# A change to a kernel

A Trainium2 kernel in Tile. Each change is traced through the code before it is run; then its result is given, and at the end why.

## The inputs

From the reference program:

~~~python
D_MODEL = 1024
BATCH = 1
SEQ = 512
DEPTH = 1
HEAD_DIM = 64
DIL_GROUPS = ((128, 1), (512, 4), (2048, 16))
DIL_HEADS = 4
DIL_WIDTH = len(DIL_GROUPS) * DIL_HEADS * HEAD_DIM
DIL_OUT = DIL_HEADS * HEAD_DIM
SWA_Q_HEADS = 16
SWA_KV_HEADS = 2
SWA_REP = SWA_Q_HEADS // SWA_KV_HEADS
SWA_WINDOW = 128
SWA_Q_WIDTH = SWA_Q_HEADS * HEAD_DIM
SWA_KV_WIDTH = SWA_KV_HEADS * HEAD_DIM
N_ALIBI_HEADS = SWA_Q_HEADS + len(DIL_GROUPS) * DIL_HEADS
ATTN_BLOCK = 128
SPLIT_SIZES = (DIL_WIDTH, DIL_WIDTH, DIL_WIDTH, SWA_Q_WIDTH, SWA_KV_WIDTH, SWA_KV_WIDTH, D_MODEL, D_MODEL)
SPLIT_POINTS = tuple(sum(SPLIT_SIZES[:i + 1]) for i in range(len(SPLIT_SIZES) - 1))
IN_COLS = sum(SPLIT_SIZES)
N_EXPERTS = 32
TOP_K = 4
D_FF = 1024
SWIGLU_LIMIT = 7.0
SWIGLU_ALPHA = 1.702
MOE_BLOCK = 128
LN_EPS = 1e-5
DEEPNORM_ALPHA = (2 * DEPTH) ** 0.25
DEEPNORM_BETA = (8 * DEPTH) ** -0.25
NEG_INF = -1e30
kernel_name = "hybrid_dilated_swa_sink_moe_deepnorm"
def setup_inputs(seed: int = 0) -> dict:
    key = jax.random.key(seed)
    ks = jax.random.split(key, 20)
    f32 = jnp.float32
    beta = DEEPNORM_BETA
    col_scale = jnp.concatenate([
        jnp.ones((2 * DIL_WIDTH,), f32), jnp.full((DIL_WIDTH,), beta, f32),
        jnp.ones((SWA_Q_WIDTH + SWA_KV_WIDTH,), f32), jnp.full((SWA_KV_WIDTH,), beta, f32),
        jnp.ones((2 * D_MODEL,), f32)])
    nrm = lambda k, shape: jax.random.normal(k, shape, f32)
    return {
        "x": nrm(ks[0], (BATCH, SEQ, D_MODEL)),
        "w_in": nrm(ks[1], (DEPTH, D_MODEL, IN_COLS)) * (D_MODEL ** -0.5) * col_scale,
        "sinks": 0.5 * nrm(ks[2], (DEPTH, SWA_Q_HEADS)),
        "w_proj_a": nrm(ks[3], (DEPTH, DIL_OUT, D_MODEL)) * (DIL_OUT ** -0.5),
        "w_proj_b": nrm(ks[4], (DEPTH, SWA_Q_WIDTH, D_MODEL)) * (SWA_Q_WIDTH ** -0.5),
        "w_out": nrm(ks[5], (DEPTH, D_MODEL, D_MODEL)) * (D_MODEL ** -0.5) * beta,
        "ln1_g": 1.0 + 0.05 * nrm(ks[6], (DEPTH, D_MODEL)),
        "ln1_b": 0.02 * nrm(ks[7], (DEPTH, D_MODEL)),
        "router_w": nrm(ks[8], (DEPTH, D_MODEL, N_EXPERTS)) * (D_MODEL ** -0.5),
        "router_b": 0.01 * nrm(ks[9], (DEPTH, N_EXPERTS)),
        "w_gate": nrm(ks[10], (DEPTH, N_EXPERTS, D_MODEL, D_FF)) * (D_MODEL ** -0.5),
        "b_gate": 0.02 * nrm(ks[11], (DEPTH, N_EXPERTS, D_FF)),
        "w_up": nrm(ks[12], (DEPTH, N_EXPERTS, D_MODEL, D_FF)) * (D_MODEL ** -0.5),
        "b_up": 0.02 * nrm(ks[13], (DEPTH, N_EXPERTS, D_FF)),
        "w_down": nrm(ks[14], (DEPTH, N_EXPERTS, D_FF, D_MODEL)) * (D_FF ** -0.5) * beta,
        "b_down": 0.02 * nrm(ks[15], (DEPTH, N_EXPERTS, D_MODEL)),
        "ln2_g": 1.0 + 0.05 * nrm(ks[16], (DEPTH, D_MODEL)),
        "ln2_b": 0.02 * nrm(ks[17], (DEPTH, D_MODEL)),
    }
def setup_inputs(seed=0):
    import zlib
    import numpy as np
    out = dict(_drawn_inputs(seed))
    spreads = {}
    factors = {'sinks': 5.587,
     'router_b': 2.882,
     'b_gate': 8.0,
     'b_up': 8.0,
     'b_down': 6.411,
     'ln2_b': 2.881}
    for name, (base, spread) in spreads.items():
        noise = np.random.default_rng([zlib.crc32(name.encode()), seed]).standard_normal(out[name].shape)
        drawn = base * np.exp(spread * noise) if base else spread * noise
        out[name] = __import__('jax').numpy.asarray(drawn.astype(out[name].dtype))
    for name, factor in factors.items():
        out[name] = (out[name] * factor).astype(out[name].dtype)
    return out
~~~

## The kernel

This version passes the check below. Parts that the changes do not touch are left out, as marked.

~~~python
from contextlib import nullcontext
import numpy as np
import concourse.bass as bass
import concourse.tile as tile
from concourse import mybir
F32 = mybir.dt.float32
F32R = mybir.dt.float32r
BF16 = mybir.dt.bfloat16
U32 = mybir.dt.uint32
I32 = mybir.dt.int32
AF = mybir.ActivationFunctionType
ALU = mybir.AluOpType
AX = mybir.AxisListType
PSUM = bass.MemoryType.PSUM
DRAM = bass.MemoryType.DRAM
P = 128
S = 512
D = 1024
KT = D // P
NE = 32
FIXED, BIG = 2, 18
R, R_SMALL = 96, 64
NT = S // P
NB_MAX = -(-(S - R_SMALL) // R)
W = 2048
ALPHA = 2.0 ** 0.25
EPS = 1e-5
FAR = 1e34
def _turns():
    big, small = list(range(FIXED, BIG)), list(range(BIG, NE))
    turns = list(range(FIXED)) + small[:2]
    middle, end = small[2:-3], small[-3:]
    for i, r in enumerate(big):
        turns += middle[i * len(middle) // len(big):(i + 1) * len(middle) // len(big)] + [r]
    return turns + end
TURNS = _turns()
SLOPES = [float(np.exp2(np.float32(-8.0) * np.float32(h) / np.float32(28))) for h in range(1, 29)]
C_ID, C_IOTA, C_COL, C_TOK = 0, 128, 256, 264
C_DST, C_GO = 272, 276
C_W = 280
M_DIL, M_SWA, M_D4, M_D16 = 0, 384, 768, 896
M_W = 1024
def decoder_kernel(tc, d):
    nc = tc.nc
    V, A, G, T = nc.vector, nc.scalar, nc.gpsimd, nc.tensor
    def mm(out, lhsT, rhs, start, stop, pos=None):
        if pos is None:
            T.matmul(out, lhsT, rhs, start=start, stop=stop)
        else:
            T.matmul(out, lhsT, rhs, start=start, stop=stop, tile_position=pos)
    cst = tc.alloc_tile_pool(name="cst", bufs=1, side="left")
    C = cst.tile([P, C_W], F32, name="C")
    ident = C[:, C_ID:C_ID + P]
    ring_a = tc.alloc_tile_pool(name="ring_a", bufs=4, side="left")
    spl = tc.alloc_tile_pool(name="spl", bufs=3, side="left")
    rt = tc.alloc_tile_pool(name="rt", bufs=1, side="left")
    last = {"load": None}
    def load_chunk(src, n, name):
        t = ring_a.tile([P, W], F32, name=name, tag="w")
        nc.sync.dma_start(t[:, :n], src[:, :n])
        return t
    turns = []
    def load_chunks(src, c0, n, name, ordered=True):
        out = []
        while len(out) < n:
            left = n - len(out)
            turn = turns.pop(next(i for i, (_, size) in enumerate(turns) if size <= left))
            turns.append(turn)
            pool, size = turn
            c = c0 + len(out)
            t = pool.tile([P, size * W], F32, name=f"{name}{c}", tag="w" if size == 1 else "v")
            with tc.issue_after(last["load"].ins) if ordered and last["load"] else nullcontext():
                last["load"] = nc.sync.dma_start(t, src[:, c * W:(c + size) * W])
            out += [[t[:, (2 * i + h) * 1024:(2 * i + h + 1) * 1024] for h in range(2)] for i in range(size)]
        return out
    def free_tiles(n):
        found = []
        while len(found) < n:
            pool, size = turn = turns.pop(0)
            turns.append(turn)
            t = pool.tile([P, size * W], F32, name=f"free{len(found)}", tag="w" if size == 1 else "v")
            found += [t[:, i * W:(i + 1) * W] for i in range(size)]
        return found[:n]
    def split_tiles(name):
        t = spl.tile([P, W], F32, name="w" + name, tag="w").bitcast(F32R)
        return t[:, :1024], t[:, 1024:]
    def split(src, n, name):
        wh, wl = split_tiles(name)
        A.copy(wh[:, :n], src)
        V.tensor_tensor(wl[:, :n], src, wh[:, :n], op=ALU.subtract)
        return wh, wl
    psA = tc.alloc_tile_pool(name="psA", bufs=2, space=PSUM)
    psS = tc.alloc_tile_pool(name="psS", bufs=2, space=PSUM)
    psT = tc.alloc_tile_pool(name="psT", bufs=2, space=PSUM)
    psO = tc.alloc_tile_pool(name="psO", bufs=2, space=PSUM)
    p_out = tc.alloc_tile_pool(name="p_out", bufs=1, side="right")
    p_x = tc.alloc_tile_pool(name="p_x", bufs=1, side="right")
    p_att = tc.alloc_tile_pool(name="p_att", bufs=1, side="right")
    warm = p_att.tile([P, S], BF16, name="warm")
    V.memset(warm, 0.0)
    A.copy(warm[:1, :8], warm[:1, :8])
    ps = psO.tile([P, S], F32, name="ps_warm", tag="o")
    for n in range(8):
        mm(ps, warm[:, :P], warm, True, True)
    oT_h = [p_out.tile([P, S], F32R, name=f"oTh{c}") for c in range(10)]
    oT_l = [p_out.tile([P, S], F32R, name=f"oTl{c}") for c in range(10)]
    xh = [p_x.tile([P, 2, S], F32R, name=f"xh{k}") for k in range(4)]
    xl = [p_x.tile([P, 2, S], F32R, name=f"xl{k}") for k in range(4)]
    def xs(part, k):
        return (xh if part == 0 else xl)[k // 2][:, k % 2, :]
    COMBOS = ((0, 0), (1, 0), (0, 1))
    def proj_tile(halves, col, ps):
        n = 0
        for hf in range(2):
            for kk in range(4):
                k = hf * 4 + kk
                for xp, wp in COMBOS:
                    w = halves[hf][wp].rearrange("p (k c) -> p k c", k=4)[:, kk, col * P:(col + 1) * P]
                    mm(ps, w, xs(xp, k), n == 0, n == 23)
                    n += 1
    def w_in_chunk(i):
        ch = load_chunk(d["w_in"][i], 2048, f"win{i}")
        return [split(ch[:, hf * 1024:(hf + 1) * 1024], 1024, f"in{i}_{hf}") for hf in range(2)]
    def first_chunk():
        ch = ring_a.tile([P, 2048], F32, name="win0", tag="w")
        halves = [split_tiles(f"in0_{hf}") for hf in range(2)]
        x_in = [ring_a.tile([P, 2048], F32, name=f"x{c}", tag="w") for c in range(2)]
        for k in range(0, KT, 2):
            x3 = x_in[k // 4][:, k % 4 * S:(k % 4 + 2) * S].rearrange("p (k s) -> p k s", k=2)
            ws = slice(k * 256, (k + 2) * 256)
            hs = slice(k % 4 * 256, (k % 4 + 2) * 256)
            nc.sync.dma_start(ch[:, ws], d["w_in"][0][:, ws])
            nc.sync.dma_start(x3, d["xT"][k // 2].rearrange("p (k s) -> p k s", k=2))
            wh, wl = halves[k // 4]
            A.copy(wh[:, hs], ch[:, ws])
            V.tensor_tensor(wl[:, hs], ch[:, ws], wh[:, hs], op=ALU.subtract)
            A.copy(xh[k // 2], x3)
            V.tensor_tensor(xl[k // 2], x3, xh[k // 2], op=ALU.subtract)
        return halves
    def qk_tile(halves, col, scale, name):
        ps = psA.tile([P, S], F32, name="ps" + name, tag="acc")
        proj_tile(halves, col, ps)
        t = p_att.tile([P, S], F32, name=name, tag="qk", bufs=10)
        A.mul(t, ps, scale)
        return t
    def tok_ap(row, g, j):
        if g == 0:
            return row[:, j * P:(j + 1) * P]
        return row.rearrange("p (i r) -> p r i", r=4)[:, j, :]
    vdil = [p_att.tile([P, NT, 256], F32, name=f"vd{g}") for g in range(3)]
    def turned_values(vT, g, out):
        ps = psT.tile([P, S], F32, name=f"vps{vT.name}", tag="t")
        for t in range(NT):
            T.transpose(ps[:, t * P:(t + 1) * P], tok_ap(vT, g, t), ident)
        A.copy(out, ps.rearrange("p (t c) -> p t c", t=NT))
    def dil_values(g):
        halves = w_in_chunk(3 + g)
        for c in range(2):
            turned_values(qk_tile(halves, c, 1.0, f"vT{g}{c}"), g, vdil[g][:, :, c * P:(c + 1) * P])
    DBLK = [(0, j, kb) for j in range(NT) for kb in (j - 1, j) if kb >= 0]
    DBLK += [(1, j, j) for j in range(NT)] + [(2, j, j) for j in range(NT)]
    def pcol(g, j, kb):
        if g == 0:
            return j * 256 + (kb - j + 1) * 128
        return 1024 + (g - 1) * 512 + j * 128
    def evac_out(ps, c):
        A.copy(oT_h[c], ps)
        V.tensor_tensor(oT_l[c], ps, oT_h[c], op=ALU.subtract)
    def dil_pair(p, qk):
        st = [p_att.tile([P, NT, 4], F32, name=f"dst{p}{g}", tag=f"dst{g}", bufs=2) for g in range(3)]
        probs = [p_att.tile([P, 2048], F32, name=f"pd{p}_{hh}", tag="probs", bufs=2) for hh in range(2)]
        for g in range(3):
            q, k = qk[g]
            for js in (((0, 1), (2, 3)) if g == 0 else ((0, 1, 2, 3),)):
                banks = [psS.tile([P, S], F32, name=f"sd{p}{hh}{g}{js[0]}", tag="s") for hh in range(2)]
                for n, j in enumerate(js):
                    for hh in range(2):
                        hs = slice(64 * hh, 64 * hh + 64)
                        if g == 0:
                            lo = max(j - 1, 0) * P
                            w = (j + 1) * P - lo
                            c0 = n * 256 + 256 - w
                            mm(banks[hh][:, c0:c0 + w], q[hs, j * P:(j + 1) * P], k[hs, lo:lo + w], True, True,
                               (64 * hh, 0))
                        else:
                            mm(banks[hh][:, j * P:(j + 1) * P], tok_ap(q[hs, :], g, j), tok_ap(k[hs, :], g, j), True,
                               True, (64 * hh, 0))
                for hh in range(2):
                    sl = SLOPES[16 + 4 * g + 2 * p + hh]
                    ps, pr = banks[hh], probs[hh]
                    if g == 0 and js[0] == 0:
                        V.scalar_tensor_tensor(pr[:, 128:512], masks[:, M_DIL:M_DIL + 384], sl,
                                               ps[:, 128:512], op0=ALU.mult, op1=ALU.add)
                        V.tensor_reduce(st[0][:, 0, hh:hh + 1], pr[:, 128:256], axis=AX.X, op=ALU.max, negate=True)
                        V.tensor_reduce(st[0][:, 1, hh:hh + 1], pr[:, 256:512], axis=AX.X, op=ALU.max, negate=True)
                    elif g == 0:
                        dst = pr[:, 512:1024].rearrange("p (b k) -> p b k", b=2)
                        V.scalar_tensor_tensor(
                            dst, masks[:, None, M_DIL + 128:M_DIL + 384].broadcast_to([P, 2, 256]), sl,
                            ps.rearrange("p (b k) -> p b k", b=2), op0=ALU.mult, op1=ALU.add)
                        V.tensor_reduce(st[0][:, 2:4, hh], dst, axis=AX.X, op=ALU.max, negate=True)
                    else:
                        m0 = M_D4 if g == 1 else M_D16
                        c0 = 1024 + (g - 1) * 512
                        dst = pr[:, c0:c0 + 512].rearrange("p (b k) -> p b k", b=4)
                        V.scalar_tensor_tensor(
                            dst, masks[:, None, m0:m0 + P].broadcast_to([P, 4, P]), sl,
                            ps.rearrange("p (b k) -> p b k", b=4), op0=ALU.mult, op1=ALU.add)
                        V.tensor_reduce(st[g][:, :, hh], dst, axis=AX.X, op=ALU.max, negate=True)
                    for j in js:
                        kb0 = max(j - 1, 0) if g == 0 else j
                        c0, c1 = pcol(g, j, kb0), pcol(g, j, j) + P
                        A.activation(pr[:, c0:c1], pr[:, c0:c1], AF.Exp, bias=st[g][:, j, hh:hh + 1],
                                     accum_out=st[g][:, j, 2 + hh:3 + hh])
        def reordered(src, n, to_dilated, name):
            ps = psO.tile([P, S], F32, name=f"rr{name}{p}", tag="o")
            for j in range(NT):
                T.transpose(tok_ap(ps[:n, :], 0 if to_dilated else 1, j), src[:, j, :], ident)
            row = p_att.tile([4, S], F32, name=f"row{name}{p}", tag="row")
            V.tensor_copy(row[:n], ps[:n, :])
            ps = psO.tile([P, S], F32, name=f"rc{name}{p}", tag="o")
            for j in range(NT):
                T.transpose(ps[:, j * n:(j + 1) * n], tok_ap(row[:n, :], 1 if to_dilated else 0, j), ident[:n, :n])
            return ps
        s0 = reordered(st[0], 4, True, "s")
        st0 = p_att.tile([P, NT, 4], F32, name=f"st0{p}", tag="st0")
        V.tensor_copy(st0, s0[:, :16].rearrange("p (j c) -> p j c", j=NT))
        sts = [st0, st[1], st[2]]
        z = p_att.tile([P, NT, 2], F32, name=f"z{p}", tag="z")
        tmp = p_att.tile([P, NT, 2], F32, name=f"ztmp{p}", tag="ztmp")
        fw = [p_att.tile([P, NT, 2], F32, name=f"fw{p}{g}", tag=f"fw{g}") for g in range(3)]
# ... lines 232 to 245 left out
        po = psO.tile([P, S], F32, name=f"po{p}", tag="o")
# ... lines 247 to 254 left out
        def values(b0, blks, turned):
            for n, (g, j, kb) in enumerate(blks):
                for hh in range(2):
                    mm(tok_ap(po[64 * hh:64 * hh + 64, :], g, j),
                       vdil[g][:, kb, (2 * p + hh) * 64:(2 * p + hh) * 64 + 64],
                       turned[hh][:, n * P:(n + 1) * P], b0 + n == 0, b0 + n == 14, (0, 64 * hh))
        for b0 in range(0, 15, 4):
            blks = DBLK[b0:b0 + 4]
            turned = []
            for hh in range(2):
                pt = psT.tile([P, S], F32, name=f"ptp{p}{hh}{b0}", tag="t")
# ... lines 266 to 268 left out
                pts = p_att.tile([P, S], F32, name=f"pts{p}{hh}{b0}", tag="pts", bufs=4)
                A.copy(pts[:, :len(blks) * P], pt[:, :len(blks) * P])
                turned.append(pts)
            todo.append((b0, blks, turned))
            if len(todo) > 1:
                values(*todo.pop(0))
        values(*todo[0])
        evac_out(po, p)
    def dil_qk(p, base):
        qk = []
        for g in range(3):
            halves = w_in_chunk(base + g) if base + g else first_chunk()
            qk.append((qk_tile(halves, 0, 0.125, f"q{p}{g}"), qk_tile(halves, 1, 1.0, f"k{p}{g}")))
        return qk
    qk0 = dil_qk(0, 0)
    masks = p_att.tile([P, M_W], F32, name="masks")
    nc.sync.dma_start(masks, d["masks"])
    nc.sync.dma_start(C, d["consts"])
    sink_bc = p_att.tile([P, 16], F32, name="sink_bc")
    nc.sync.dma_start(sink_bc, d["sinks"].partition_broadcast(P))
    nsink = p_att.tile([P, 16], F32, name="nsink")
# ... lines 290 to 298 left out
    vswa = p_att.tile([P, NT, P], F32, name="vswa")
    turned_values(vT, 0, vswa)
    def swa_probs(i, q):
        nm = p_att.tile([P, 2, NT], F32, name=f"snm{i}", tag="snm", bufs=2)
        den = p_att.tile([P, 2, NT], F32, name=f"sden{i}", tag="sden", bufs=2)
        es = p_att.tile([P, 2, NT], F32, name=f"ses{i}", tag="ses", bufs=2)
        pr = p_att.tile([P, 2048], F32, name=f"pb{i}", tag="probs", bufs=2)
        pr4 = pr.rearrange("p (h j k) -> p h j k", h=2, j=NT)
        for js in ((0, 1), (2, 3)):
            banks = [psS.tile([P, S], F32, name=f"ss{i}{js[0]}{hh}", tag="s") for hh in range(2)]
# ... lines 309 to 340 left out
    def swa_values(i, pr4, den):
        po = psO.tile([P, S], F32, name=f"pob{i}", tag="o")
        turned = []
        def values(j):
            kbs = [j] if j == 0 else [j - 1, j]
            for n, kb in enumerate(kbs):
                for hh in range(2):
                    c0 = (hh * len(kbs) + n) * P
                    mm(po[64 * hh:64 * hh + 64, j * P:(j + 1) * P], vswa[:, kb, 64 * hh:64 * hh + 64],
                       turned[j][:, c0:c0 + P], kb == kbs[0], kb == j, (0, 64 * hh))
        for j in range(NT):
# ... lines 352 to 356 left out
            pt = psT.tile([P, S], F32, name=f"ptb{i}{j}", tag="t")
# ... lines 358 to 363 left out
            pts = p_att.tile([P, S], F32, name=f"ptsb{i}{j}", tag="pts", bufs=4)
            A.copy(pts[:, :n * P], pt[:, :n * P])
            turned.append(pts)
            if j >= 2:
                values(j - 2)
# ... lines 369 to 382 left out
    ring_b = tc.alloc_tile_pool(name="ring_b", bufs=1, side="left")
    ring_m = tc.alloc_tile_pool(name="ring_m", bufs=2, side="left")
    merged = [ring_m.tile([P, 8, S], F32R, name=f"merged{c}", tag="v") for c in range(2)]
    mh = [merged[c // 4][:, c % 4, :] for c in range(KT)]
    ml = [merged[c // 4][:, 4 + c % 4, :] for c in range(KT)]
    p_gate = tc.alloc_tile_pool(name="p_gate", bufs=2, side="left")
    bh = rt.tile([96, 3072], BF16, name="bh")
    for c in range(6):
        cs = slice(c * 512, (c + 1) * 512)
        bt = p_gate.tile([96, 512], F32, name=f"bt{c}", tag="bt", bufs=1)
# ... lines 393 to 400 left out
    for dt in range(KT):
        halves = w_in_chunk(14 + dt)
        sg = []
        for n in range(2):
            ps = psA.tile([P, S], F32, name=f"psg{dt}{n}", tag="acc")
            proj_tile(halves, n, ps)
            s = p_gate.tile([P, S], F32, name=f"sg{dt}{n}", tag=f"sg{n}")
            A.activation(s, ps, AF.Sigmoid)
            sg.append(s)
        ch = load_chunk(d["w_proj"][dt], 1280, f"wpj{dt}")
        parts = [split(ch[:, hf * 640:(hf + 1) * 640], 640, f"pj{dt}_{hf}") for hf in range(2)]
        for n, cs in enumerate((range(0, 2), range(2, 10))):
            ps = psS.tile([P, S], F32, name=f"psp{dt}{n}", tag="s")
# ... lines 414 to 425 left out
    ring_c = tc.alloc_tile_pool(name="ring_c", bufs=1, side="right")
    ring_e = tc.alloc_tile_pool(name="ring_e", bufs=2, side="right")
    dpool = tc.alloc_tile_pool(name="dp", bufs=1, space=DRAM)
    y_dram = dpool.tile([S + P, D], F32, name="y_dram")
    acc_dram = dpool.tile([S + P, D], F32, name="acc_dram")
    mo1 = tc.alloc_tile_pool(name="mo1", bufs=1, side="right")
    p_y = tc.alloc_tile_pool(name="p_y", bufs=1, side="right")
    p_ln = tc.alloc_tile_pool(name="p_ln", bufs=1, side="left")
    g1 = p_ln.tile([P, D], F32, name="g1")
    b1 = p_ln.tile([P, D], F32, name="b1")
    rw = p_ln.tile([P, KT, NE], F32, name="rw")
    rb = p_ln.tile([P, NE], F32, name="rb")
    yT_tiles = [[mo1.tile([P, 4, P], F32, name=f"yTb{n}{h}", tag=("xg0", "ys0")[h], bufs=2) for h in range(2)]
                for n in range(2)]
    r_tiles = [p_y.tile([P, D], F32, name=f"r{t}") for t in range(NT)]
# ... lines 441 to 446 left out
    ubf = p_ln.tile([P, P], BF16, name="ubf")
    V.tensor_scalar(ubf, C[:, C_IOTA:C_IOTA + P], C[:, C_COL:C_COL + 1], None, op0=ALU.is_gt)
    obf = p_ln.tile([P, P], BF16, name="obf")
    G.memset(obf, 1.0)
    maskb = p_ln.tile([P, NT, NE], BF16, name="maskb")
    pos1 = rt.tile([P, NT, NE], F32, name="pos1")
    cnt = rt.tile([P, NE], F32, name="cnt")
    gat = rt.tile([P, NT, NE], F32, name="gat")
    known = rt.tile([P, NT, 2], BF16, name="known")
    G.tensor_copy(known[:, :, 0], C[:, C_TOK:C_TOK + NT])
    G.memset(known[:, :, 1], 1.0)
    def norm_stats(r, sums, sq, eps, pool, name):
        nmu = pool.tile([P, 1], F32, name="nmu" + name, tag="nmu", bufs=2)
        rs = pool.tile([P, 1], F32, name="rs" + name, tag="rs", bufs=2)
        V.tensor_scalar(nmu, sums[:, 0:1], sums[:, 1:2], -1.0 / D, op0=ALU.add, op1=ALU.mult)
        A.activation(sq, r, AF.Square, bias=nmu, accum_out=rs)
        A.activation(rs, rs, AF.Sqrt, bias=eps, scale=1.0 / D)
        V.reciprocal(rs, rs)
        return nmu, rs
    for pool in (psO, psT, psS, psA):
        pool.release()
    psM = tc.alloc_tile_pool(name="psM", bufs=1, space=PSUM, reuse_waits="tile")
    psA = tc.alloc_tile_pool(name="psA2", bufs=2, space=PSUM, reuse_waits="tile")
    psT = tc.alloc_tile_pool(name="psT2", bufs=2, space=PSUM, reuse_waits="tile")
    banks = [(psT, "t"), (psT, "t"), (psA, "acc"), (psA, "acc"), (psM, "m0"), (psM, "m1"), (psM, "m2"), (psM, "m3")]
    mix = [[banks[2 * t + n][0].tile([P, S], F32, name=f"mx{t}{n}", tag=banks[2 * t + n][1]) for n in range(2)]
           for t in range(NT)]
    def mix_step(t, k, w, ns=(0, 1)):
        for xp, wp in COMBOS:
            for n in ns:
                mm(mix[t][n], (mh if xp == 0 else ml)[k][:, t * P:(t + 1) * P], w[wp][:, n * 512:(n + 1) * 512],
                   k == 0 and (xp, wp) == (0, 0), k == KT - 1 and (xp, wp) == (0, 1))
    def norm_tile(t):
        y = r_tiles[t]
        yT = yT_tiles[t % 2]
        sums = p_ln.tile([P, 2], F32, name=f"sums{t}", tag="sums", bufs=2)
# ... lines 483 to 500 left out
        for n in range(2):
            pt = psT.tile([P, S], F32, name=f"yTp{t}{n}", tag="t")
# ... lines 503 to 506 left out
    def small(shape, name, tp, dt=F32, pool=rt):
        return pool.tile([P] + shape, dt, name=f"{name}{tp}", tag=name, bufs=2 if pool is rt else 1)
    def scratch(name, n):
        return mo.tile([P, S], F32, name=name, tag="t0h")[:, :n]
    def choose(oh, if8):
        V.tensor_tensor(oh, C[:, None, None, C_IOTA:C_IOTA + NE].broadcast_to([P, 2, 4, NE]),
                        if8[:, :, 0:4, None].broadcast_to([P, 2, 4, NE]), op=ALU.is_equal)
    def logits(pl, t, yT):
        for k in range(KT):
            mm(pl[:, t % 2 * NE:(t % 2 + 1) * NE], yT[k // 4][:, k % 4, :], rw[:, k, :], k == 0, k == KT - 1)
    def route_places(tp, pl):
# ... lines 518 to 531 left out
        pp = psA.tile([P, S], F32, name=f"pp{tp}", tag="acc")
# ... lines 533 to 552 left out
    def info_of(name, weight, pool):
        info = pool.tile([P, NT, 5], BF16, name=f"info{name}", tag="info", bufs=2)
        rest = pool.tile([P, NT], F32, name=f"rest{name}", tag="rest", bufs=2)
        V.tensor_copy(info[:, :, :2], known)
        src = weight
        for n in range(3):
            V.tensor_copy(info[:, :, 2 + n], src)
            if n < 2:
                V.tensor_tensor(rest, src, info[:, :, 2 + n], op=ALU.subtract)
                src = rest
        return info
    def w_out_splits(c):
        ch = load_chunk(d["w_out"][c], 2048, f"wo{c}")
        return [split(ch[:, kk * 1024:(kk + 1) * 1024], 1024, f"wo{c}{kk}") for kk in range(2)]
# ... lines 567 to 575 left out
    for t in range(NT):
# ... lines 577 to 580 left out
        if t % 2 == 0:
            pl = psA.tile([P, S], F32, name=f"pl{t}", tag="acc")
        logits(pl, t, yT)
        if t % 2:
            picks.append(route_places(t // 2, pl))
    pc = psA.tile([P, S], F32, name="pc", tag="acc")
    for t in range(NT):
# ... lines 588 to 593 left out
    BLOCKS = ((0, 2, y_half, acc_half), (1, 4, y_quarter, acc_quarter))
    def slots(name, n_blocks, place, which, info, pool, tag):
        out = []
        pms = []
        for n, pieces, table, _ in BLOCKS[:n_blocks]:
            oh = mo1.tile([P, NT, P], BF16, name=f"oh{n}{name}", tag=f"oh{n}", bufs=2)
# ... lines 600 to 604 left out
            pm = pool.tile([P, S], F32, name=f"pm{n}{name}", tag=tag)
            for t in range(NT):
                mm(pm[:, :info.shape[2]], oh[:, t, :], info[:, t, :], t == 0, t == NT - 1)
            dst = mo1.tile([P, 1], F32, name=f"dst{n}{name}", tag=f"dst{n}", bufs=2)
            ix = mo1.tile([P, 1], U32, name=f"ix{n}{name}", tag=f"ix{n}", bufs=4)
# ... lines 610 to 613 left out
            x = mo1.tile([P, w], F32, name=f"xg{n}{name}", tag=f"xg{n}", bufs=2)
            G.indirect_dma_start(out=x, out_offset=None, in_=table,
                                 in_offset=bass.IndirectOffsetOnAxis(ap=ix[:, 0:1], axis=0))
            out.append((x, ix, oh))
            pms.append(pm)
        sel = mo1.tile([96, 64], BF16, name=f"sel{name}", tag="sel", bufs=3)
        V.tensor_scalar(sel, C[:96, C_COL + 3:C_COL + 4].to_broadcast([96, 64]), which, None, op0=ALU.is_equal)
        return out, sel, pms
    def weight_of(name, n, pm):
        sw = mo1.tile([P, 1], F32, name=f"sw{n}{name}", tag=f"sw{n}", bufs=4)
        V.tensor_reduce(sw, pm, axis=AX.X, op=ALU.add)
        return sw
    def late_weights(e, state, info, pool, tag):
        sws = []
        for n in range(2):
            pm = pool.tile([P, S], F32, name=f"pw{n}{e}", tag=tag)
            for t in range(NT):
                mm(pm[:, :3], state[0][n][2][:, t, :], info[:, t, 2:], t == 0, t == NT - 1)
            sws.append(weight_of(e, n, pm[:, :3]))
        return sws
    def all_slots(name, n_blocks, place, which, weight, pool, tag):
        state = slots(name, n_blocks, place, which, info_of(name, weight, mo1), pool, tag)
        return state, [weight_of(name, n, state[2][n][:, 2:5]) for n in range(n_blocks)]
    def picked_columns(name, one):
        cols = []
        for what, src in (("place", pos1), ("weight", gat)):
            prod = mo1.tile([P, NT, NE], F32, name=f"{what}_of{name}", tag="prod", bufs=2)
            V.tensor_tensor(prod, src, one[:, None, :].broadcast_to([P, NT, NE]), op=ALU.mult)
            col = mo1.tile([P, NT], F32, name=f"{what}{name}", tag=what, bufs=2)
            V.tensor_reduce(col, prod, axis=AX.X, op=ALU.add)
            cols.append(col)
        return cols
    states, sws = {}, {}
# ... lines 647 to 650 left out
    psX = tc.alloc_tile_pool(name="psX", bufs=3, space=PSUM, reuse_waits="tile")
    psD = tc.alloc_tile_pool(name="psD", bufs=1, space=PSUM, reuse_waits="tile")
    psG = tc.alloc_tile_pool(name="psG", bufs=1, space=PSUM, reuse_waits="tile")
    mo = tc.alloc_tile_pool(name="mo", bufs=1, side="left", reuse_waits="tile")
    def transposed(n, src, name):
        pieces, tiles = (2, 4) if n == 0 else (4, 2)
        pt = psX.tile([P, S], F32, name=f"pt{name}", tag="t")[:, :tiles * P]
        for b in range(tiles):
            T.transpose(pt[:, b * P:(b + 1) * P], src[:, b * P:(b + 1) * P], ident)
        t = mo.tile([P, tiles, pieces, P // pieces], F32, name="t" + name, tag=f"t{n}{name[0]}")
        A.copy(t, pt.rearrange("p (b h s) -> p b h s", b=tiles, h=pieces))
        return t
    def rows_of_x(state, name):
        return [transposed(n, block[0], f"x{n}{name}") for n, block in enumerate(state[0])]
    def add_rows(ys, state):
        for n, pieces, _, acc in BLOCKS[:len(ys)]:
            G.indirect_dma_start(out=acc, out_offset=bass.IndirectOffsetOnAxis(ap=state[0][n][1][:, 0:1], axis=0),
                                 in_=ys[n], in_offset=None, compute_op=ALU.add)
    def packed_mm(n, out, lhsT, rhs, start, stop):
        pieces = 2 if n == 0 else 4
        m, w = P // pieces, D // pieces
        for h in range(pieces):
            last["mm"] = T.matmul(out[m * h:m * h + m, :], lhsT, rhs[:, h * w:(h + 1) * w], start=start, stop=stop,
                                  tile_position=(0, m * h), skip_group_check=True)
    def ffn(e, src, state, sw, xt, midway=None, next_rows=None):
        sel = state[1]
        n_blocks = len(state[0])
        chunks = load_chunks(src, 0, 8, f"we{e}_", e != "o")
        pg = [[psG.tile([P, S], F32, name=f"pga{e}{n}", tag=f"a{n}") for n in range(2)]]
        pd = [psD.tile([P, S], F32, name=f"pda{e}", tag="a")]
        if n_blocks > 1:
            pgB = psG.tile([P, S], F32, name=f"pgb{e}", tag="b")
            pg.append([pgB[:, :256], pgB[:, 256:]])
            pd.append(psD.tile([P, S], F32, name=f"pdb{e}", tag="b")[:, :256])
        def biases(n):
            for g in range(2):
                packed_mm(n, pg[n][g], sel[:, :64 if n == 0 else 32], bh[:, g * D:(g + 1) * D], n == 0 or g == 0, False)
        def products(n, g, ks=range(KT)):
            tiles = 4 if n == 0 else 2
            for k in ks:
                packed_mm(n, pg[n][g], xt[n][:, k % tiles, k // tiles, :], chunks[4 * g + k // 2][k % 2],
                          False, k == KT - 1)
        def gate_of(n):
            gt = pg[n][0]
            V.tensor_scalar(gt, gt, 7.0, None, op0=ALU.min)
            A.activation(gt, gt, AF.Gelu_apprx_sigmoid)
        def gated(n):
            gt, up = pg[n]
            h = mo.tile([P, 512 if n == 0 else 256], F32, name=f"up{n}{e}", tag=f"up{n}")
            V.tensor_scalar(h, up, 7.0, -7.0, op0=ALU.min, op1=ALU.max)
            V.scalar_tensor_tensor(h, h, 1.0, gt, op0=ALU.add, op1=ALU.mult)
            return h
        def down(n, ht, downs):
            slots_n, tiles = (64, 4) if n == 0 else (32, 2)
            packed_mm(n, pd[n], sel[:, :slots_n], bh[:, 2 * D:], True, False)
            for k in range(KT):
                packed_mm(n, pd[n], ht[:, k % tiles, k // tiles, :],
                          downs[k // 2][k % 2], False, k == KT - 1)
        def ys_of(n):
            y = mo1.tile([P, 512 if n == 0 else 256], F32, name=f"ys{n}{e}", tag=f"ys{n}", bufs=2)
            A.mul(y, pd[n], sw()[n])
            return y
        step = 4 if e == 0 else KT
        biases(0)
        for g in range(2):
            for k0 in range(0, KT, step):
                with tc.issue_after(last["mm"].ins):
                    products(0, g, range(k0, k0 + step))
                if n_blocks > 1:
                    with tc.issue_after(last["mm"].ins):
                        if (g, k0) == (0, 0):
                            biases(1)
                        products(1, g, range(k0, k0 + step))
            if g == 0:
                gate_of(0)
            else:
                hA = gated(0)
        if n_blocks > 1:
            gate_of(1)
            hB = gated(1)
        with tc.issue_after(last["mm"].ins):
            if n_blocks > 1:
                htA = transposed(0, hA, f"h0{e}")
            if midway is not None:
                midway()
            if n_blocks == 1:
                if next_rows is not None:
                    next_rows()
                htA = transposed(0, hA, f"h0{e}")
            downs = load_chunks(src, 8, 4, f"we{e}_", e != "o")
            down(0, htA, downs)
        if n_blocks > 1:
            with tc.issue_after(last["mm"].ins):
                htB = transposed(1, hB, f"h1{e}")
                if next_rows is not None:
                    next_rows()
                down(1, htB, downs)
        return [ys_of(n) for n in range(n_blocks)]
    xts = {0: rows_of_x(states[0], 0)}
    rank = rt.tile([P, NE], F32, name="rank")
    order = rt.tile([P, NE], F32, name="order")
    order_i = rt.tile([1, NE], I32, name="order_i")
    def rank_experts():
        key = mo.tile([P, NE], F32, name="key")
        table = mo.tile([P, NE, NE], BF16, name="table", tag="t0h")
        by = lambda a, other: (a[:, None, :] if other else a[:, :, None]).broadcast_to([P, NE, NE])
        number = C[:, C_IOTA:C_IOTA + NE]
        V.scalar_tensor_tensor(key, cnt, float(NE), number, op0=ALU.mult, op1=ALU.subtract)
        V.tensor_scalar(key[:, :FIXED], number[:, :FIXED], -1.0, float(NE * (S + 1)), op0=ALU.mult, op1=ALU.add)
        V.tensor_tensor(table, by(key, True), by(key, False), op=ALU.is_gt)
        V.tensor_reduce(rank, table, axis=AX.X, op=ALU.add)
        V.tensor_tensor(table, by(rank, True), by(number, False), op=ALU.is_equal)
        V.tensor_tensor(table, table, by(number, True), op=ALU.mult)
        V.tensor_reduce(order, table, axis=AX.X, op=ALU.add)
        V.tensor_copy(order_i, order[0:1])
    G.dma_start(acc_dram[(NT - 1) * P:S, :], r_tiles[NT - 1])
    rank_experts()
    for tp in range(2):
        route_weights(tp, *picks[tp])
    first_info = [info_of(e, gat[:, :, e], mo1) for e in range(FIXED)]
    p_y.release()
    ring_d = tc.alloc_tile_pool(name="ring_d", bufs=1, side="right", reuse_waits="tile")
    turns += [(ring_b, 2), (ring_b, 1), (ring_e, 2), (ring_e, 2), (ring_c, 1)] + [(ring_a, 1)] * 4
    turns += [(ring_m, 2)] * 2 + [(ring_d, 2)] + [(spl, 1)] * 3
    ln2 = []
    def ln2_rows():
        row, out = free_tiles(2)
        ones = mo.tile([1, P], F32, name="ones")
        G.memset(ones, 1.0)
        nc.sync.dma_start(row[:1, :D], d["ln2_g"][None, :])
        nc.sync.dma_start(row[:1, D:], d["ln2_b"][None, :])
        for n in range(4):
            cs = slice(n * 512, (n + 1) * 512)
            ps = (psG, psD)[n % 2].tile([P, S], F32, name=f"psl{n}", tag="b")
            mm(ps, ones, row[:1, cs], True, True)
            A.copy(out[:, cs], ps)
        ln2.extend((out[:, :D], out[:, D:]))
    def expert(i):
        def midway():
            if i == 0:
                for e in range(FIXED):
                    sws[e] = late_weights(e, states[e], first_info[e], psX, "t")
            if i == NE - 1:
                ln2_rows()
            if i + 2 < NE:
                r = TURNS[i + 2]
                one = mo1.tile([P, NE], F32, name=f"one{i + 2}", tag="one", bufs=2)
                V.tensor_scalar(one, rank, float(r), None, op0=ALU.is_equal)
                place, weight = picked_columns(i + 2, one)
                states[i + 2], sws[i + 2] = all_slots(i + 2, 2 if r < BIG else 1, place[:, :, None],
                                                      order[:96, r:r + 1], weight, psX, "t")
        def next_rows():
            if i + 1 < NE:
                xts[i + 1] = rows_of_x(states[i + 1], i + 1)
        if i < FIXED:
            src = d["w_exp"][i]
        else:
            with tc.issue_after(last["load"].ins):
                er = nc.values_load(order_i[:, TURNS[i]:TURNS[i] + 1], engines=[mybir.EngineType.SP], min_val=0,
                                    max_val=NE - 1)
            src = d["w_exp"][bass.ds(er, 1)][0]
        return ffn(i, src, states[i], lambda: sws[i], xts.pop(i), midway, next_rows)
    with tc.issue_after(last["yT"].ins), tc.issue_after(last["place"].ins):
        add_rows(expert(0), states[0])
    for i in range(1, NE - 1):
        add_rows(expert(i), states[i])
    ys_last, = expert(NE - 1)
    free = free_tiles(3)
    goes = free[0][:, :S]
    to = mo.tile([P, 1], F32, name="to")
    to_t = mo.tile([P, NT], F32, name="to_t")
    V.tensor_copy(to, states[NE - 1][0][0][1])
    V.tensor_scalar(to, to, C[:, C_GO:C_GO + 1], None, op0=ALU.subtract)
    for t in range(NT):
        V.tensor_scalar(to_t[:, t:t + 1], to, 0.5, float(-t * P), op0=ALU.mult, op1=ALU.add)
        V.tensor_scalar(goes[:, t * P:(t + 1) * P], C[:, C_IOTA:C_IOTA + P], to_t[:, t:t + 1], None, op0=ALU.is_equal)
    r_last = [free[1 + t // 2][:, t % 2 * D:(t % 2 + 1) * D] for t in range(NT)]
    def load_sums():
        for t in range(NT):
            nc.sync.dma_start(r_last[t], acc_dram[t * P:(t + 1) * P, :])
    with tc.issue_after(last["load"].ins):
        load_sums()
    cap = mo.tile([P, NE], F32, name="cap")
    V.tensor_scalar(cap, rank, float(BIG), None, op0=ALU.is_lt)
    V.tensor_scalar(cap, cap, float(R - R_SMALL), float(R_SMALL), op0=ALU.mult, op1=ALU.add)
    V.tensor_tensor(cnt, cnt, cap, op=ALU.subtract)
    cum = [mo.tile([P, NE], F32, name=f"cum{n}") for n in range(2)]
    V.tensor_scalar(cum[0], cnt, 0.0, None, op0=ALU.is_gt)
    for j in range(1, NB_MAX):
        V.scalar_tensor_tensor(cum[0], cnt, float(j * R), cum[0], op0=ALU.is_gt, op1=ALU.add)
    for n, step in enumerate((1, 2, 4, 8, 16)):
        a, b = cum[n % 2], cum[1 - n % 2]
        V.tensor_copy(b[:, :step], a[:, :step])
        V.tensor_tensor(b[:, step:], a[:, step:], a[:, :NE - step], op=ALU.add)
    cum = cum[1]
    total = mo.tile([1, 1], I32, name="total")
    V.tensor_copy(total, cum[0:1, NE - 1:NE])
    blk = mo.tile([P, 1], F32, name="blk")
    V.memset(blk, 0.0)
    n_more = nc.values_load(total, min_val=0, max_val=NT * 4 * P // R_SMALL)
    with tc.If(n_more > 0):
        with tc.For_i(0, n_more, 1):
            done = mo.tile([P, NE], F32, name="done")
            eb = mo.tile([P, 1], F32, name="eb")
            base = mo.tile([P, 1], F32, name="base")
            ei = mo.tile([1, 1], I32, name="ei")
            V.tensor_scalar(done, cum, blk, None, op0=ALU.is_le)
            V.tensor_reduce(eb, done, axis=AX.X, op=ALU.add)
            V.tensor_copy(ei, eb[0:1])
            V.tensor_tensor(done, done, cum, op=ALU.mult)
            V.tensor_reduce(base, done, axis=AX.X, op=ALU.max)
            V.tensor_tensor(base, blk, base, op=ALU.subtract)
            V.tensor_scalar(blk, blk, 1.0, None, op0=ALU.add)
            one = mo.tile([P, NE], F32, name="one")
            V.tensor_scalar(one, C[:, C_IOTA:C_IOTA + NE], eb, None, op0=ALU.is_equal)
            first = mo.tile([P, 1], F32, name="first")
            V.tensor_tensor(done, cap, one, op=ALU.mult)
            V.tensor_reduce(first, done, axis=AX.X, op=ALU.add)
            V.scalar_tensor_tensor(base, base, float(R), first, op0=ALU.mult, op1=ALU.add)
            place, weight = picked_columns("o", one)
            V.tensor_scalar(place, place, base, None, op0=ALU.subtract)
            er = nc.values_load(ei, engines=[mybir.EngineType.SP], min_val=0, max_val=NE - 1)
            state, sw = all_slots("o", 2, place[:, :, None], eb[:96], weight, psX, "t")
            ys = ffn("o", d["w_exp"][bass.ds(er, 1)][0], state, lambda: sw, rows_of_x(state, "o"))
            add_rows(ys, state)
        load_sums()
    banks = [(psG, "a0"), (psG, "a1"), (psG, "b"), (psD, "b"), (psX, "t"), (psX, "t"), (psX, "t"), (psD, "a")]
    def last_rows(t):
        r = r_last[t]
        part_sums = mo.tile([P, 2], F32, name=f"fsums{t}", tag="fsums", bufs=NT)
        for n in range(2):
            cs = slice(n * 512, (n + 1) * 512)
            pool, tag = banks[2 * t + n]
            ps = pool.tile([P, S], F32, name=f"psf{t}{n}", tag=tag)
            half = slice(64 * n, 64 * n + 64)
            mm(ps, goes[half, t * P:(t + 1) * P], ys_last[half, :], True, True, (64 * n, 0))
            V.scalar_tensor_tensor(r[:, cs], ps, 1.0, r[:, cs], op0=ALU.mult, op1=ALU.add,
                                   accum_out=part_sums[:, n:n + 1])
        sq = mo.tile([P, 512], F32, name=f"fsq{t}", tag=("up0", "t0h")[t % 2]).bitcast(BF16)
        return norm_stats(r, part_sums, sq, C[:, C_COL + 5:C_COL + 6], mo, f"f{t}")
    def last_norm(t, nmu, rs):
        r = r_last[t]
        g, b = ln2
        if t < NT - 1:
            V.tensor_tensor(nmu, nmu, rs, op=ALU.mult)
            A.activation(r, r, AF.Identity, bias=nmu, scale=rs)
        for n in range(2):
            cs = slice(n * 512, (n + 1) * 512)
            if t < NT - 1:
                V.tensor_tensor(r[:, cs], r[:, cs], g[:, cs], op=ALU.mult)
                V.tensor_tensor(r[:, cs], r[:, cs], b[:, cs], op=ALU.add)
            else:
                V.scalar_tensor_tensor(r[:, cs], r[:, cs], nmu, g[:, cs], op0=ALU.add, op1=ALU.mult)
                V.scalar_tensor_tensor(r[:, cs], r[:, cs], rs, b[:, cs], op0=ALU.mult, op1=ALU.add)
            nc.sync.dma_start(d["out"][t * P:(t + 1) * P, cs], r[:, cs])
    A.activation(blk[:1], C[:1, C_COL:C_COL + 1], AF.Sqrt)
    stats = [last_rows(t) for t in range(2)]
    for t in range(NT):
        if t + 2 < NT:
            stats.append(last_rows(t + 2))
        last_norm(t, *stats[t])
    for pool in (ring_d, mo1, ring_e, ring_c):
        pool.release()
    for pool in (mo, psG, psD, psX, dpool, ring_m, ring_b, rt, spl, ring_a, cst):
        pool.release()
def _consts():
    i = np.arange(P)
    c = np.zeros((P, C_W), np.float32)
    c[:, C_ID:C_ID + P] = np.eye(P)
    c[:, C_IOTA:C_IOTA + P] = i[None, :]
    c[:, C_COL] = i
    c[:, C_COL + 1] = S + i
    c[:, C_COL + 2] = S // 2 - (S + i)
    c[:, C_TOK:C_TOK + NT] = i[:, None] + P * np.arange(NT)[None, :] - S // 2
    c[:, C_COL + 3] = i % 32
    c[:, C_COL + 4] = EPS
    c[:, C_COL + 5] = EPS / ALPHA ** 2
    for n, m in enumerate((64, 32)):
        pieces = P // m
        c[:, C_DST + 2 * n + 1] = pieces * S + i
        c[:, C_DST + 2 * n] = pieces * S // 2 + i // m - (pieces * S + i)
    c[:, C_GO] = i // 64
    m = np.zeros((P, M_W), np.float32)
    far = lambda dist, ok: np.where(ok, -dist, -FAR)
    q, k = i[:, None], i[None, :]
    w = q - np.arange(256)[None, :] + P
    for c0, most in ((M_DIL, 128), (M_SWA, 127)):
        m[:, c0:c0 + P] = far(q - k, q >= k)
        m[:, c0 + P:c0 + 384] = far(w, (w >= 0) & (w <= most))
    m[:, M_D4:M_D4 + P] = far(4 * (q - k), q >= k)
    m[:, M_D16:M_D16 + P] = far(4 * (q - k), (q >= k) & ((q - k) % 4 == 0))
    return c, m
def _layout(x, w_in, sinks, w_proj_a, w_proj_b, w_out, ln1_g, ln1_b, router_w, router_b,
            w_gate, b_gate, w_up, b_up, w_down, b_down, ln2_g, ln2_b):
# ... lines 945 to 948 left out
    def add(*cols):
        w = np.concatenate(cols, axis=1)
        chunks.append(w.reshape(2, 4, P, 256).transpose(2, 0, 1, 3).reshape(P, 2048))
    tile_of = lambda a, i: a[:, i * P:(i + 1) * P]
    for g in range(3):
# ... lines 954 to 983 left out
def kernel(**inputs):
    import concourse.bacc as _bacc
    from concourse.bass_utils import run_bass_kernel_spmd as _run
    nc = _bacc.Bacc("TRN2", target_bir_lowering=False, num_devices=1)
    arrays = {f"in_{k}_dram": v for k, v in _layout(**inputs).items()}
    d = {k[3:-5]: nc.dram_tensor(k, v.shape, mybir.dt.from_np(v.dtype), kind="ExternalInput").ap()
         for k, v in arrays.items()}
    d["out"] = nc.dram_tensor("out_0_dram", (S, D), F32, kind="ExternalOutput").ap()
    with tile.TileContext(nc) as tc:
        decoder_kernel(tc, d)
    r = _run(nc, [arrays], core_ids=[0])
    return r.results[0]["out_0_dram"].reshape(1, S, D)
~~~

## The check

Each version is built for the chip and then run in the instruction-level simulator with its race detector on. The run must end, and the outputs must be finite and agree with the reference within bounds. A version can fail by a data race, a semaphore race, a deadlock, NaN or inf, wrong values, a read of memory that it has not written, or a refusal by the build. The simulator fills memory that was never written with NaN and refuses most reads of bytes that still belong to an earlier tile. Tile gives a tile its slot at its first write; tiles of one tag take their slots in the order in which the code first writes them, while other ready work may be reordered; a deadlock over slots is found when the kernel is built.

## Change 1, to the kernel above

~~~diff
--- before.py
+++ after.py
@@ -790,8 +790,6 @@
             if i == 0:
                 for e in range(FIXED):
                     sws[e] = late_weights(e, states[e], first_info[e], psX, "t")
-            if i == NE - 1:
-                ln2_rows()
             if i + 2 < NE:
                 r = TURNS[i + 2]
                 one = mo1.tile([P, NE], F32, name=f"one{i + 2}", tag="one", bufs=2)
@@ -802,6 +800,8 @@
         def next_rows():
             if i + 1 < NE:
                 xts[i + 1] = rows_of_x(states[i + 1], i + 1)
+        if i == NE - 1:
+            ln2_rows()
         if i < FIXED:
             src = d["w_exp"][i]
         else:
~~~

### Trace

1. The diff, hunk by hunk.
 - Hunk 1 drops `if i == NE - 1: ln2_rows()` from `midway`, between the 8-chunk load and the 4-chunk load of expert 31.
 - Hunk 2 calls it in `expert`, before `ffn` and before the register load. It touches `turns`, two ring regions, `ones` in `mo`, tag "b" of `psG` and `psD`, two SP DMAs, four matmuls and four ScalarE copies.

2. Names: `ln2_rows`, `ln2`, `psG`, `psD` and `mo` all exist before `expert` runs. `NE - 1` is reached once, so `ln2` still gets two entries before `last_norm`. The fp32 operands `ones` and `row[:1, cs]` are unchanged; N = 512 is one bank.

3. The rotation decides which slots are used. Letters: B2, b1 (ring_b), E2 E2, C1, A1 x4, M2 M2, D2, S1 x3 (spl), 21 units. Expert 0 takes B b E E C, then A A A A. Expert 1 takes M M D S S, then S B b. Expert 2 takes E E C A A A, then A M and, with one unit left, skips to S. Expert 3: M D S S B, then b E and a skip to C. Expert 4: E A A A A M, then S M and a skip to S. The queue is then D S B b E C E A A A A M S M S.

4. Expert 5: D S B b E / C E A. Expert 6: A A A M S M / S D S. Expert 7: B b E C E / A A A A. Expert 8: M S M S D / S B b. Expert 9: E C E A A A / A M S. Expert 10: M S D S B / b E C. Expert 11: E A A A A M / S M S. The queue now equals that after expert 4, so the period is 7. Expert 30 matches expert 9 and leaves M S D S B b E C E A A A A M S.

5. Old order at expert 31: M S D S B; `free_tiles(2)` gives b (row) and E (out); downs C E A; `free_tiles(3)` A A A. Overflow body: M S M S D / S B b. Nothing there touches the held E or A tiles.

6. New order: `free_tiles(2)` pops M, one 2-unit tile, with `row` as its first half and `out` as its second. The load of 8 takes S D S B b, then skips to C. Downs take E E, and the final `free_tiles(3)` takes A A A. The queue is A M S M S D S B b C E E A A A.

7. Can the overflow body take the slot of `ln2`? Its load of 8 is A (chunk 0), M (1, 2), S (3), M (4, 5), S (6), S (7, a skip); its load of 4 is D B. It wants two ring_m tiles. `bufs=2`, and one slot is held by `out` until `last_norm`, after the loop. This is the suspicious place.

8. Does the second M tile wait for ever? Slots come from a free pool, so it may take whichever is released. The first M tile holds chunks 1 and 2, read by `chunks[4 * g + k // 2]` with g = 0, k = 2..5, by both blocks. Gate products need chunks 0..3 only: A, M and S, all loaded earlier on SP. They finish without chunk 4, the first M tile is released, and the second load takes that slot. Up products come later, and downs D B queue behind. The chain ends: slower, no cycle. `out` keeps its slot.

9. The A tile in the body: ring_a has 4 slots, 3 held by `goes` and `r_last`; the fourth was last an expert 30 chunk, consumed. S is taken three times against `bufs=3`, none held. D and B held expert 31 weights, read before. No other held tile is wanted.

10. The M slot at `ln2_rows`: ring_m last carried chunks of experts 29 and 30, each read by matmuls already earlier in the code. The row DMAs wait for a release that depends on nothing later. The expert 31 loads take no M.

11. PSUM: `psG`/`psD` tag "b" at the new place. `TURNS` ends in experts above `BIG`, so expert 31 has one block and allocates no "b". Earlier "b" users are done with by their own readers. The matmuls lie outside `issue_after`, but the row DMAs and slot releases still order them. The four matmuls alternate two banks, each emptied by `A.copy`.

12. Within one tile, matmuls read columns 0..2047 of partition 0 and copies write columns 2048..4095: no overlap. Each `cs` is loaded by one of the two DMAs before use. `last["load"]` and `last["mm"]` are not changed by `ln2_rows`, so the register load keeps its anchor.

13. Weighing: space and values are unchanged. The riskiest new access is the second ring_m load in the overflow body while `out` is held; it closes because gate products read only chunks 0..3 and free the first ring_m tile. The remaining doubt is how the builder hands out that slot inside the loop. The forecast is a pass.

Verdict before the run: it passes the check (chance of passing: 84 in 100).

### Result

The version deadlocked.

~~~text
DeadlockException: Deadlock detected!
Tile weo_1_11227 (needed by I-11120, BassTileConditionalBlock from kernel.py::851) is waiting for a slot of tag 'v' of pool 'ring_m' (bufs=2); only 1 of that tag's slots is held (by free0_10948), but this control-flow block can't start until as many are free as its body uses.
If the tiles on a line above must be live at the same time, raise bufs= for their tag or give some of them another tag.
  line 992, in kernel: with tile.TileContext(nc) as tc:
~~~

## Trying a fix

Step 7 found the place; step 8 wrongly let it pass. `free0_10948` holds one of `ring_m`'s 2 slots, and the block of line 851, using both, cannot start; `last_norm` keeps `out` until after it. The repair here puts `ln2` where the body needs fewer slots: one `ring_e` tile.

~~~diff
--- before.py
+++ after.py
@@ -74,8 +74,8 @@
             out += [[t[:, (2 * i + h) * 1024:(2 * i + h + 1) * 1024] for h in range(2)] for i in range(size)]
         return out
-    def free_tiles(n):
+    def free_tiles(n, among=None):
         found = []
         while len(found) < n:
-            pool, size = turn = turns.pop(0)
+            pool, size = turn = turns.pop(next(i for i, (p, _) in enumerate(turns) if among is None or p is among))
             turns.append(turn)
             t = pool.tile([P, size * W], F32, name=f"free{len(found)}", tag="w" if size == 1 else "v")
@@ -775,5 +775,5 @@
     ln2 = []
     def ln2_rows():
-        row, out = free_tiles(2)
+        row, out = free_tiles(2, ring_e)
         ones = mo.tile([1, P], F32, name="ones")
         G.memset(ones, 1.0)
~~~

By step 6's letters, expert 31 now loads M S D S B, then b C E; `free_tiles(3)` gives A A A. The body takes A M S E M, then S D S. That needs both M slots, three S, one D, one A of the four less three held, and one E of the two less one held: all available. The risk is the exact fit in `ring_a` and `ring_e`; no space is added. A pass is likely. Chance of passing: 88 in 100.

The patched version passed the check.

The run confirms the cause: with the LN2 rows in a ring_e tile, the kernel builds and passes the check; it was not run on a chip. The patch cures the fault for the check and keeps the earlier call. It gives up some freedom: both ring_e tiles were last handed to expert 30, so the row loads wait for some of that expert's gate products. The three edits were tested together.

## Why change 1 failed

The rule comes from the message: here the `tc.If` block can start only when `ring_m` has as many free slots as its body uses. Appending the popped entry in `free_tiles` returns it to the rotation although `out` is still to be read.

In the passing kernel the call took b and E. The body then took M S M S D and S B b, so E was not wanted and `row` in b was already dead.

On a chip. The build stops while the instructions are being ordered, so no program exists and nothing reaches a chip.

The trace in hindsight. Step 8 went wrong. Step 7 had the right place and the right counts: two ring_m tiles wanted, one slot held by `out`. Step 8 then asked whether the second M load could reuse the first one's slot: "They finish without chunk 4, the first M tile is released, and the second load takes that slot."

That treats the body of `with tc.If(n_more > 0):` like straight-line code. It assumed, unchecked, that granting slots tile by tile inside the block was enough, with no count at the block's entry. The block's slots must be free before it starts, so the early release of chunks 1 and 2 does not count.

The test was a count at the block's entry: slots of each tag used in the body plus slots held across it, against `bufs`. For ring_m that is 2 + 1 against 2. For ring_a it is 1 + 3 against 4, which fits, and for spl 3 + 0 against 3. Step 13 repeated the same closure. In the patched version ring_m counts 2 + 0 against 2 and ring_e 1 + 1 against 2. The rotations of steps 6 and 7, on which the counts rest, hold.

To carry over. When a change shifts a slot rotation or moves a tile that is still held when a control-flow block such as `tc.If` starts, count per tag the slots the body uses plus those of earlier tiles that are read in the block or after it, against `bufs`. Releases inside the body do not help the block to start.
